# A change to a kernel

A Trainium2 kernel in Tile. Each change is traced through the code before it is run; then its result is given, and at the end why.

## The inputs

From the reference program:

~~~python
D_MODEL = 1024
BATCH = 1
SEQ = 512
DEPTH = 1
D_MIX = D_MODEL
D_LRU = D_MIX // 2
LRU_BLOCKS = 8
LRU_BLOCK = D_LRU // LRU_BLOCKS
CONV_WIDTH = 4
LRU_C = 8.0
N_HEADS = 8
N_KV_HEADS = 2
GQA_GROUP = N_HEADS // N_KV_HEADS
HEAD_DIM = (D_MIX - D_LRU) // N_HEADS
D_ATTN = N_HEADS * HEAD_DIM
WINDOW = 128
BLOCK_Q = 128
D_FF = 2816
RMS_EPS = 1e-6
D_IN = 2 * D_LRU + (N_HEADS + 2 * N_KV_HEADS) * HEAD_DIM
MASK_VALUE = -1e30
kernel_name = "hybrid_rglru_swa_sink_macaron"
_drawn_inputs = setup_inputs
def setup_inputs(seed: int = 0) -> dict:
    key = jax.random.key(seed)
    ks = jax.random.split(key, 32)
    f32 = jnp.float32
    def nrm(k, shape, scale):
        return jax.random.normal(k, shape, f32) * scale
    def gain(k, n):
        return 1.0 + 0.05 * jax.random.normal(k, (DEPTH, n), f32)
    u = jax.random.uniform(ks[13], (DEPTH, D_LRU), f32, 0.9, 0.999)
    return {
        "x": jax.random.normal(ks[0], (BATCH, SEQ, D_MODEL), f32),
        "ffn1_pre_g": gain(ks[1], D_MODEL),
        "ffn1_w_gu": nrm(ks[2], (DEPTH, D_MODEL, 2 * D_FF), D_MODEL ** -0.5),
        "ffn1_w_down": nrm(ks[3], (DEPTH, D_FF, D_MODEL), D_FF ** -0.5),
        "ffn1_post_g": gain(ks[4], D_MODEL),
        "mix_pre_g": gain(ks[5], D_MODEL),
        "w_in": nrm(ks[6], (DEPTH, D_MODEL, D_IN), D_MODEL ** -0.5),
        "conv_w": nrm(ks[7], (DEPTH, CONV_WIDTH, D_LRU), CONV_WIDTH ** -0.5),
        "conv_b": nrm(ks[8], (DEPTH, D_LRU), 0.01),
        "w_rg": nrm(ks[9], (DEPTH, LRU_BLOCKS, LRU_BLOCK, LRU_BLOCK), LRU_BLOCK ** -0.5),
        "b_rg": nrm(ks[10], (DEPTH, D_LRU), 0.01),
        "w_ig": nrm(ks[11], (DEPTH, LRU_BLOCKS, LRU_BLOCK, LRU_BLOCK), LRU_BLOCK ** -0.5),
        "b_ig": nrm(ks[12], (DEPTH, D_LRU), 0.01),
        "lru_lambda": jnp.log(u) - jnp.log1p(-u),
        "sinks": nrm(ks[14], (DEPTH, N_HEADS), 1.0),
        "g_lru_out": gain(ks[15], D_LRU),
        "g_attn_out": gain(ks[16], D_ATTN),
        "w_o": nrm(ks[17], (DEPTH, D_MIX, D_MODEL), D_MIX ** -0.5),
        "mix_post_g": gain(ks[18], D_MODEL),
        "ffn2_pre_g": gain(ks[19], D_MODEL),
        "ffn2_w_gu": nrm(ks[20], (DEPTH, D_MODEL, 2 * D_FF), D_MODEL ** -0.5),
        "ffn2_w_down": nrm(ks[21], (DEPTH, D_FF, D_MODEL), D_FF ** -0.5),
        "ffn2_post_g": gain(ks[22], D_MODEL),
    }
def setup_inputs(seed=0):
    import zlib
    import numpy as np
    out = dict(_drawn_inputs(seed))
    spreads = {}
    factors = {'conv_b': 2.778, 'b_rg': 39.638, 'b_ig': 28.127, 'ffn2_post_g': 3.582}
    for name, (base, spread) in spreads.items():
        noise = np.random.default_rng([zlib.crc32(name.encode()), seed]).standard_normal(out[name].shape)
        drawn = base * np.exp(spread * noise) if base else spread * noise
        out[name] = __import__('jax').numpy.asarray(drawn.astype(out[name].dtype))
    for name, factor in factors.items():
        out[name] = (out[name] * factor).astype(out[name].dtype)
    return out
~~~

## The kernel

This version passes the check below. Parts that the changes do not touch are left out, as marked.

~~~python
from contextlib import ExitStack
import concourse.bass as bass
import concourse.tile as tile
from concourse import mybir
from concourse.masks import make_identity
from concourse._compat import with_exitstack
F32 = mybir.dt.float32
F32R = mybir.dt.float32r
U8 = mybir.dt.uint8
AF = mybir.ActivationFunctionType
ALU = mybir.AluOpType
AX = mybir.AxisListType
P = 128
T = 512
NB = T // P
D = 1024
KD = D // P
F = 2816
FC = F // P
C = 512
KC = C // P
HD = 64
# ... lines 23 to 29 stand in the diff
CLASSIC1, CLASSIC2 = 4, 6
SEVEN_DOWN1, SEVEN_DOWN2 = (4, 16), (6, 18)
PUMPS = [(2, 1)] * 8 + [(1, 1), (1, 0), (4, 0)]
FILLS = {1: 4, 2: 5, 4: 5, 5: 5, 7: 5}
WARM = 6
AHEAD = 4
LATE = 3
ROWS = [
    ("ffn1_post_g", KD), ("mix_pre_g", KD), ("mix_post_g", KD), ("ffn2_pre_g", KD),
    ("conv_w", 4 * KC), ("conv_b", KC), ("b_rg", KC), ("b_ig", KC), ("lru_lambda", KC),
    ("g_lru_out", KC), ("g_attn_out", KC),
]
class Weights:
    def __init__(self):
        self.raws, self.tiles, self.left, self.units = [], {}, [], []
        self.loaded = self.rounded = self.split = self.taken = 0
        self.ready, self.todo, self.owed = {}, [], []
    def raw(self, load):
        self.raws.append(load)
        self.left.append(0)
        return len(self.raws) - 1
    def unit(self, raw, cast, low, pre=None):
        self.units.append((raw, cast, low, pre))
        self.left[raw] += 1
    def load(self, n=1):
        for _ in range(n):
            self.load_one()
    def load_one(self):
        if self.loaded < len(self.raws):
            self.tiles[self.loaded] = self.raws[self.loaded]()
            self.loaded += 1
    def round(self):
        if self.rounded < len(self.units):
            raw, cast, _, pre = self.units[self.rounded]
            if pre:
                pre()
            self.ready[self.rounded] = cast(self.tiles[raw])
            self.rounded += 1
    def fill(self, n, early=False):
        while self.split < min(self.taken + n, len(self.units)):
            if self.rounded == self.split:
                self.round()
            raw, _, low, _ = self.units[self.split]
            low(self.tiles[raw], *self.ready[self.split])
            self.split += 1
            self.left[raw] -= 1
            if not self.left[raw]:
                if self.owed:
                    self.owed.pop(0)()
# ... lines 79 to 82 left out
    def later(self, n, fn, *args):
        self.todo.append((self.taken + n, fn, args))
    def take(self, ahead=AHEAD):
        self.fill(1 + ahead, ahead >= AHEAD)
        self.taken += 1
        todo, self.todo = self.todo, []
        for i, fn, args in todo:
            if i <= self.taken:
                fn(*args)
            else:
                self.todo.append((i, fn, args))
        return self.ready.pop(self.taken - 1)
@with_exitstack
def tile_layer(ctx: ExitStack, tc: tile.TileContext, out: bass.AP, **ins: bass.AP):
    nc = tc.nc
    pe, dve, act, pool, sync = nc.tensor, nc.vector, nc.scalar, nc.gpsimd, nc.sync
    const = ctx.enter_context(tc.tile_pool(name="const", bufs=1))
    big = ctx.enter_context(tc.tile_pool(name="big", bufs=1))
    wpool = ctx.enter_context(tc.tile_pool(name="wpool", bufs=1))
    tmp = ctx.enter_context(tc.tile_pool(name="tmp", bufs=2))
    small = ctx.enter_context(tc.tile_pool(name="small", bufs=4))
    psum = ctx.enter_context(tc.tile_pool(name="psum", bufs=8, space=bass.MemoryType.PSUM))
    hbm = ctx.enter_context(tc.tile_pool(name="hbm", bufs=1, space=bass.MemoryType.DRAM))
    E = mybir.EngineType
    ctx.enter_context(tc.manual_schedule(engines={E.PE, E.DVE, E.Activation, E.Pool, E.SP}))
    ALL = slice(0, T)
    HALF = [slice(0, T // 2), slice(T // 2, T)]
    HALF_D = [slice(0, T), slice(T, D)]
    def bank(name):
# ... lines 112 to 117 stand in the diff
    w1, w2, w_in, w_o = ins["ffn1_w_gu"], ins["ffn2_w_gu"], ins["w_in"], ins["w_o"]
    def load_raw(srcs, nk, w, name):
        raw = wpool.tile([P, nk * w], F32, tag="raw", name=f"raw_{name}", bufs=NRAW).rearrange("p (k c) -> p k c", k=nk)
        o = 0
        for src in srcs:
            n = src.shape[1]
            sync.dma_start(raw[:, :, o:o + n], src.rearrange("(k p) c -> p k c", p=P))
# ... lines 125 to 137 left out
    def w_tiles(nk, c, name):
        return (wpool.tile([P, nk, c], F32R, tag="whi", name=f"whi_{name}", bufs=NWS),
                wpool.tile([P, nk, c], F32R, tag="wlo", name=f"wlo_{name}", bufs=NWS))
    def add_unit(r, part, nk, c, name, low=dve):
        def two(t, like):
            return t.rearrange("p k (i d) -> p k i d", i=2) if len(like.shape) == 4 else t
        def cast(raw):
            x, (hi, lo) = part(raw), w_tiles(nk, c, name)
            for ks in shared.parts if low is shared else [slice(0, nk)]:
                act.copy(two(hi, x)[:, ks], x[:, ks])
            return hi, lo
        def take_low(raw, hi, lo):
            x = part(raw)
# ... lines 151 to 155 left out
    def add_cols(src, c, nk, name, r0=0, low=(dve, dve)):
        return add_pair([src[0, r0 * P:(r0 + nk) * P, c * P:(c + 2) * P]], nk, f"{name}{c}_", low)
# ... lines 158 to 163 left out
    def add_quad(w_gu, f, name):
        half = slice(0, D // 2), slice(D // 2, D)
        srcs = [[w_gu[0, ks, o + f * P:o + (f + 2) * P] for o in (0, F)] for ks in half]
        rx, ry = (W.raw(lambda i=i: load_raw(srcs[i], 4, 4 * P, f"{name}{'xy'[i]}{f}_")) for i in range(2))
        gate, up = slice(0, 2 * P), slice(2 * P, 4 * P)
        a, c, b, d = (rx, gate), (rx, up), (ry, gate), (ry, up)
        def of(block):
            return W.tiles[block[0]][:, :, block[1]]
        def unit(block, n, pre=None):
            def cast(raw):
                assert ry < W.loaded
                hi, lo = w_tiles(4, 2 * P, f"{name}{n}{f}_")
# ... lines 176 to 189 left out
    def add_octo(w_gu, f, name):
        def srcs(half, q):
            r = half * (D // 2) + q * 2 * P
            return [w_gu[0, r:r + 2 * P, o + f * P:o + (f + 4) * P] for o in (0, F)]
        rx, ry = ([W.raw(lambda half=half, q=q: load_raw(srcs(half, q), 2, 8 * P, f"{name}{'xy'[half]}{f}{q}_")) for q in range(2)] for half in range(2))
        gate, up = slice(0, T), slice(T, 2 * T)
        def of(block):
            return W.tiles[block[0]][:, :, block[1]]
        def unit(block, n, pre=None):
            def cast(raw):
                hi, lo = w_tiles(2, T, f"{name}{n}{f}_")
# ... lines 201 to 216 left out
    def add_seven_down(wd, f, name):
        rx, ry = (W.raw(lambda i=i: load_raw([wd[0, (f + k) * P:(f + k + 2) * P, HALF_D[i]] for k in (0, 2)], 2, D, f"{name}{'yx'[i]}d{f}_")) for i in (1, 0))
        first, second = HALF_D
        b11, b21, b12, b22 = (ry, first), (ry, second), (rx, first), (rx, second)
# ... lines 221 to 245 left out
    for g, (f0, f1) in enumerate(GROUPS1):
# ... lines 247 to 284 left out
    for f0, f1 in GROUPS2:
# ... lines 286 to 341 left out
    half_g = const.tile([P, KD], F32, name="half_g")
    nsink = const.tile([P, 8], F32, name="nsink")
    def colrange(name):
        lo, n = col_of[name]
# ... lines 346 to 348 left out
    def make_cols():
# ... lines 350 to 352 left out
        dve.tensor_scalar(half_g, colrange("ffn1_post_g"), 0.5, None, op0=ALU.mult)
        dve.tensor_scalar(nsink, sinks, -1.0, None, op0=ALU.mult)
    def mm3(ps, w, k, x, start, stop):
        (hi, lo), (xh, xl) = w, x
        pe.matmul(ps, hi[:, k, :], xh, start=start, stop=False)
        pe.matmul(ps, hi[:, k, :], xl, start=False, stop=False)
        pe.matmul(ps, lo[:, k, :], xh, start=False, stop=stop)
# ... lines 360 to 367 left out
    def k_high(ws, banks, xs, sl, ks):
        for k in ks:
            xh = xs[k][0][:, sl]
            for (hi, lo), ps in zip(ws, banks):
                pe.matmul(ps[:, sl], hi[:, k, :], xh, start=k == 0, stop=False)
                pe.matmul(ps[:, sl], lo[:, k, :], xh, start=False, stop=False)
    def k_low(ws, banks, xs, sl):
        n = len(xs)
        for (hi, lo), ps in zip(ws, banks):
# ... lines 377 to 382 left out
    class InvRms:
        def __init__(self, accs, mean, half, name, eps=eps):
            self.accs, self.mean, self.half, self.name, self.eps = accs, mean, half, name, eps
        def stats(self):
            self.ps = ps = bank(f"rms_{self.name}")
            for i in range(2):
                b = 2 * self.half + i
# ... lines 390 to 404 left out
    def stream():
        xs = [wpool.tile([P, 4 * T], F32, tag="raw", name=f"xT{i}", bufs=NRAW) for i in range(2)]
        return xs, [x[:, c * T:(c + 1) * T] for x in xs for c in range(4)]
    x_tiles, xT = stream()
    xT_hbm = [hbm.tile([P, 4 * T], F32, name=f"xT_hbm{i}") for i in range(2)]
    def x_parts(name):
        return [(t2k(f"xh_{name}{c}", F32R), t2k(f"xl_{name}{c}", F32R)) for c in range(KD)]
# ... lines 412 to 415 left out
    class Next:
        def __init__(self, name, pre=None, gain=None, dealt=False):
# ... lines 418 to 421 left out
            self.acc = tmp.tile([P, T], F32, tag="acc", name=f"acc_n{name}", bufs=3)
            self.rms = [InvRms([self.acc], mean_d, h, f"n{name}{h}") for h in range(2)]
            self.R = None
# ... lines 425 to 428 left out
        def sum_squares(self, h):
            sl = HALF[h]
            for c in range(KD):
                if c == 0:
                    act.activation(self.acc[:, sl], xT[c][:, sl], AF.Square)
                else:
                    sq = square(xT[c][:, sl], sl, f"n{self.name}{c}{h}")
                    (dve if h else pool).tensor_add(self.acc[:, sl], self.acc[:, sl], sq)
        def stats(self):
            for h in range(2):
                self.rms[h].stats()
        def spread(self):
            if self.R is None:
                self.R = big.tile([P, T], F32, tag="R", name=f"R_{self.name}")
                for h in range(2):
                    act.copy(self.R[:, HALF[h]], self.rms[h].spread())
# ... lines 445 to 452 stand in the diff
                dve.scalar_tensor_tensor(x.rearrange("p (b t) -> p b t", b=NB) if self.dealt else x, dealt(xT[c]), self.gain(c), dealt(self.R), op0=ALU.mult, op1=ALU.mult)
            act.copy(b11[:, l], xa[:, l])
            dve.tensor_sub(t13[:, l], xa[:, r], xa[:, l])
            dve.tensor_sub(t13[:, r], xb[:, r], xa[:, r])
            dve.tensor_sub(t24[:, l], xb[:, r], t13[:, l])
            dve.tensor_sub(t24[:, r], xb[:, l], t24[:, l])
            for h, x in zip(highs, (xb, t13, t24)):
                act.copy(h, x)
            self.made = n, xa, b11, highs, (xb, t13, t24)
        def lows(self, k):
            n, xa, b11, highs, xs = self.made
            l, r = HALF
            dve.tensor_sub(b11[:, r], xa[:, l], b11.bitcast(F32)[:, l])
            self.t["b11", k] = b11[:, l], b11[:, r]
            for s, h, x, names in zip(("b2", "t13", "t24"), highs, xs, (("b21", "b22"), ("t1", "t3"), ("t2", "t4"))):
                lo = t2k(f"{s}l_{n}", F32R)
# ... lines 469 to 471 left out
    class Residual:
        def __init__(self, name, gain):
            self.name, self.gain, self.two = name, gain, False
            self.ys = [None] * KD
            self.acc, self.acc2 = (tmp.tile([P, T], F32, tag="acc", name=f"acc{i}_{name}", bufs=3) for i in "ab")
            self.rms = [InvRms([self.acc2], mean_d, h, f"{name}{h}") for h in range(2)]
        def chunk(self, c, ps, part=None, eng=pool, first=None):
            if part is not None:
                (dve.tensor_sub if c >= KD // 2 else dve.tensor_add)(part, ps, part)
            else:
                part = t2k(f"y_{self.name}{c}")
                dve.tensor_copy(part, ps)
            self.ys[c] = part
            self.two = self.two or eng is not pool
            acc = self.acc if eng is pool else self.acc2
            if (c == 0) if first is None else first:
                act.activation(acc, part, AF.Square)
            else:
                eng.tensor_add(acc, acc, square(part, ALL, f"{self.name}{c}"))
        def late(self, c, ps, part, h):
            sl = HALF[h]
            if part is not None:
                self.ys[c] = part
                (dve.tensor_sub if c >= KD // 2 else dve.tensor_add)(part[:, sl], ps[:, sl], part[:, sl])
            else:
                if self.ys[c] is None:
                    self.ys[c] = t2k(f"y_{self.name}{c}")
                dve.tensor_copy(self.ys[c][:, sl], ps[:, sl])
        def late_square(self, c, h):
            self.sq = square(self.ys[c][:, HALF[h]], HALF[h], f"{self.name}{c}{h}")
        def late_add(self, h, first):
            sl = HALF[h]
            if first and not self.two:
                dve.tensor_add(self.acc2[:, sl], self.acc[:, sl], self.sq)
                return
            if first:
                dve.tensor_add(self.acc2[:, sl], self.acc2[:, sl], self.acc[:, sl])
            dve.tensor_add(self.acc2[:, sl], self.acc2[:, sl], self.sq)
        def scale(self, c, h, bc):
            y = self.ys[c][:, HALF[h]]
            dve.scalar_tensor_tensor(y, y, self.gain(c), bc, op0=ALU.mult, op1=ALU.mult)
        def add(self, c, h):
            sl = HALF[h]
            (pool if c % 2 else dve).tensor_add(xT[c][:, sl], self.ys[c][:, sl], xT[c][:, sl])
    def boundary(res, late, xs, parts, nxt, name):
        for i, (c, w) in enumerate(late):
            b = product(w, xs, HALF[0], f"{name}y{c}0")
            res.late(c, b, parts and parts[c], 0)
            res.late_square(c, 0)
            res.late_add(0, i == 0)
            W.fill((2, 3, 3)[i])
        def steps(ks, h, bc):
            for k in ks:
                res.scale(k, h, bc)
            for k in ks:
                res.add(k, h)
# ... lines 528 to 530 left out
        def spread(h):
            bcs[h] = res.rms[h].spread()
# ... lines 533 to 536 left out
        hooks = [{}, {n // 2: res.rms[0].stats, n // 2 + 1: lambda: W.fill(4)}, {0: spread_a}]
        for i, (c, w) in enumerate(late):
            b = product(w, xs, HALF[1], f"{name}y{c}1", hooks[i])
            if i == LATE - 1:
                for k in (2, 3):
                    res.scale(k, 0, bcs[0])
                res.add(2, 0)
                res.add(3, 0)
                res.late_add(1, False)
            res.late(c, b, parts and parts[c], 1)
            if i == LATE - 1:
                nxt.high(2, 0)
            res.late_square(c, 1)
            if i == 0:
                res.late_add(1, True)
        res.scale(4, 0, bcs[0])
# ... lines 553 to 560 left out
        banks = [bank(f"{name}n{i}") for i in range(4)]
# ... lines 562 to 585 left out
    class Hidden:
# ... lines 587 to 612 left out
        def form(self, name, x):
            self.high(name, x)
            self.low(name)
        def seven_left(self, f, x, second):
            self.blocks[second, 0] = x
            self.form("a12" if second else "a11", x)
        def seven_right(self, f, x, second):
            self.blocks[second, 1] = x
            a11, a21 = self.blocks[0, 0], self.blocks[0, 1]
            if not second:
                s3 = wt(f"s3{self.name}{f}")
                dve.tensor_sub(s3, a11, a21)
                self.form("s3", s3)
                return
            a12, a22 = self.blocks[1, 0], x
            s1, s2, s4 = (wt(f"{s}{self.name}{f}") for s in ("s1", "s2", "s4"))
            dve.tensor_sub(s1, a22, a21)
            dve.scalar_tensor_tensor(s2, s1, -1.0, a11, op0=ALU.mult, op1=ALU.subtract)
            for name, y in (("a22", a22), ("s1", s1), ("s2", s2)):
                W.later(1, self.high, name, y)
            def last_sum():
                dve.scalar_tensor_tensor(s4, s2, -1.0, a12, op0=ALU.mult, op1=ALU.subtract)
                self.high("s4", s4)
                self.low("s1")
            self.steps = [lambda: self.low("s2"), last_sum, lambda: self.low("s4"), lambda: self.low("a22")]
        def quad(self, f, last, ahead, seven_down=False, beside=lambda i: None):
            n = f"{self.name}{f}"
            l, r = HALF
            hs = None if seven_down else [(t2k(f"hh{n}{j}", F32R), t2k(f"hl{n}{j}", F32R)) for j in range(2)]
            def seven(b, form, first, ahead=AHEAD):
                hi, lo = W.take(ahead)
                for j in range(2):
                    o, js = b[:, HALF[j]], slice(j * P, (j + 1) * P)
                    for k in range(4):
                        xh, xl = self.nxt.t[form, k]
                        for i, (w, x) in enumerate(((hi, xh), (hi, xl), (lo, xh))):
                            pe.matmul(o, w[:, k, js], x, start=first and i + j + k == 0, stop=k == 3 and i == 2, skip_group_check=True)
            def low_parts(x, h):
                if seven_down:
                    (self.seven_right if h else self.seven_left)(f, x, last)
                    return
                def own(t):
                    return t.rearrange("p (t b) -> p b t", b=NB)[:, 2 * h:2 * h + 2] if self.nxt.dealt else t[:, HALF[h]]
# ... lines 656 to 662 left out
            def last_half():
                dve.tensor_mul(g1, g1, u4)
            A, D, B = (bank(f"{s}{n}") for s in "adb")
            p1, p7, u4 = (wt(f"{s}{n}") for s in ("p1", "p7", "u4"))
            u2, g1 = ((t2k if seven_down else wt)(f"{s}{n}") for s in ("u2", "g1"))
            seven(A, "b11", True)
# ... lines 669 to 673 left out
            act.copy(u2, A)
# ... lines 675 to 683 left out
            dve.tensor_add(u2, u2, D)
            dve.tensor_mul(u2, p1, u2)
            W.later(1, low_parts, u2, 0)
            beside(5)
            seven(A, "b22", False, ahead)
            act.activation(g1, A, AF.Silu)
            if last:
                last_half()
                low_parts(g1, 1)
            else:
                W.later(1, last_half)
                W.later(2, low_parts, g1, 1)
            if not seven_down:
                for j in range(2):
                    self.hs[f + j] = hs[j]
        def octo(self, f, beside):
# ... lines 700 to 703 left out
            h_hbm = hbm.tile([4 * P, T], F32, name=f"h_{n}")
            def seven(b, form, first, i):
                for q in range(2):
                    hi, lo = W.take()
                    for tb in range(2):
                        blk = slice(tb * P, (tb + 1) * P)
                        for k in range(2):
                            xh, xl = self.nxt.t[form, 2 * q + k]
                            for j, (x, w) in enumerate(((xh, hi), (xl, hi), (xh, lo))):
# ... lines 713 to 717 left out
            def turned(xs, h):
                for tb, x in enumerate(xs):
                    dve.transpose(z.rearrange("p (j n b) -> p b j n", n=32, b=NB)[:, 2 * h + tb], x.rearrange("p (j n) -> p j n", n=32))
                def put():
                    for i in range(4):
                        sync.dma_start(h_hbm[:, i * P:(i + 1) * P].rearrange("(j a) n -> a j n", a=32), z[32 * i:32 * (i + 1)].rearrange("p (j n) -> p j n", n=P))
                if h:
# ... lines 725 to 734 stand in the diff
            seven(A, "b11", True, 0)
            each(act.copy, B, A)
            seven(Dd, "t3", True, 1)
            each(act.copy, p7, Dd)
            seven(A, "t2", False, 2)
            each(act.copy, u2, A)
# ... lines 741 to 746 left out
            each(add, u2, Dd)
            each(mul, u2, p1)
            W.later(1, turned, u2, 0)
            seven(A, "b22", False, 6)
            each(silu, g1, A)
            W.later(1, each, mul, g1, u4)
            W.later(1, turned, g1, 1)
            return h_hbm
# ... lines 755 to 763 stand in the diff
                self.seven_left(f, x[0, 0], 0)
            return {2: [fetch], 3.5: [begin], 4.5: [lambda: self.seven_right(f, x[0, 1], 0)], 5: [lambda: self.seven_left(f, x[1, 0], 1)],
                    5.5: [lambda: self.seven_right(f, x[1, 1], 1)], 6: [lambda: self.steps.pop(0)()]}
        def fetched(self, f, h_hbm):
            for c in range(f, f + 4):
                x = t2k(f"hx{self.name}{c}")
                sync.dma_start(x, h_hbm[(c - f) * P:(c - f + 1) * P])
                self.u[c] = x
        def classic(self, n, banks, extra, ahead=AHEAD):
            xs, nxt = self.nxt.xs, self.nxt
            extra = dict(extra)
            def beside(i):
                for fn, k in extra.get(i, ()):
                    fn(k)
            for f in range(2, n):
                pg = product(W.take(ahead), xs, name=f"pg{self.name}{f}", hooks={4: nxt.stats} if f == 2 and nxt.R is None else {})
# ... lines 780 to 794 left out
                pu = product(W.take(ahead), xs, name=f"pu{self.name}{f}")
# ... lines 796 to 800 left out
            return [self.hs.pop(f) for f in range(n)]
        def chunks(self, f0, f1, ahead=AHEAD):
            for f in range(f0, f1, 2):
                self.quad(f, f == f1 - 2, ahead if f == f1 - 2 else AHEAD)
            return [self.hs.pop(f) for f in range(f0, f1)]
        def last_chunks(self, f, h_hbm, extra):
            self.fetched(f, h_hbm)
            todo = list(range(f, f + 4))
            self.quad(f + 4, True, AHEAD, beside=lambda i: (extra.get(i, lambda: None)(), self.split(todo.pop(0)) if i > 1 else None))
            return [self.hs.pop(c) for c in range(f, f + 6)]
        def seven_forms(self, f):
            self.forms, self.blocks = {}, {}
            for i in (0, 1):
                self.quad(f + 2 * i, i, AHEAD, True)
            return self.forms
    def seven_down(hid, f, one, part, forms=None):
        forms = forms or hid.seven_forms(f)
        A, B, Dd, E_ = ([bank(f"y{s}{hid.name}{f}{i}") for i in range(2)] for s in "abde")
        for banks, form, blocks in ((A, "a11", []), (Dd, "s3", [(1, 1)]), (B, "a12", [(0, 0)]), (A, "s2", [(1, 0)]),
                                    (E_, "s4", [(0, 1)]), (Dd, "a22", [(1, 0)]), (A, "s1", [(1, 1), (0, 1)])):
            one(banks, W.take(), forms[form], form in ("a11", "s3", "s4"))
            if form == "a11":
                for i in range(2):
                    act.copy(B[i], A[i])
            if hid.steps:
                hid.steps.pop(0)()
            for i in range(2 if form != "a11" else 0):
                st = t2k("stage")
                act.copy(st, banks[i])
                for half, dh in blocks:
                    o = part(half, dh, i)
                    pool.dma_start(o, st.rearrange("p (a b) -> p a b", a=2) if len(o.shape) == 3 else st, accum_op=ALU.add)
    n1 = Next("a", gain=lambda c: g1[:, c:c + 1], dealt=True)
    ssx = const.tile([P, 2 * NB], F32, name="ssx")
    g1 = const.tile([P, KD], F32, name="g1")
    def turn_early():
        tp = [bank(f"xtp{c}0") for c in (0, 2)]
        for i in range(2):
# ... lines 839 to 849 left out
    def turned_high(h, c, tp, eng=act):
        for j in range(2):
            x, g = n1.xs[c + j], g1[:, c + j:c + j + 1]
            if eng is act:
# ... lines 854 to 856 left out
    def turned_low(h, c, tp):
        for j in range(2):
            x_low(n1.xs[c + j], tp[:, HALF[j]], g1[:, c + j:c + j + 1], HALF[h])
# ... lines 860 to 864 left out
        (hi, lo), sl = ws[j], slice(4 * i, 4 * i + 4)
        return hi[:, sl, :], lo[:, sl, :], first_raw[(0, F)[j], i]
    def first_hi(j, i):
        hi, lo, raw = piece(j, i)
        act.copy(hi, raw)
    def first_lo(j, i, eng=dve):
        hi, lo, raw = piece(j, i)
        eng.tensor_sub(lo, raw, hi.bitcast(F32))
    class InvRmsX(InvRms):
        def early(self):
            b = 4 * self.half
# ... lines 876 to 890 left out
    dve.tensor_copy(g1, g1_ps[:, :KD])
    spin(6)
    banks = [bank(f"a_first{i}") for i in range(4)]
    def passes(js, ks, part=0, xpart=0, stop=False):
        for j in js:
            for k in ks:
                pe.matmul(banks[j][:, HALF[0]], ws[j][part][:, k, :], n1.xs[k][xpart][:, HALF[0]],
                          start=k == 0 and part == xpart, stop=stop and k == KD - 1)
# ... lines 899 to 924 left out
    ws += [W.take(0) for _ in range(2)]
# ... lines 926 to 930 left out
    for b in range(NB):
# ... lines 932 to 947 left out
    n1.sums(0)
# ... lines 949 to 951 left out
    n1.sums(1)
    n1.lows(1)
    make_cols()
    def decay_factor():
        lam = colrange("lru_lambda")
        def s4(name):
            return const.tile([P, KC], F32, name=name)
        nabs = s4("nabs")
        dve.tensor_scalar(nabs, lam, -1.0, None, op0=ALU.mult)
        dve.tensor_tensor(nabs, nabs, lam, op=ALU.min)
        z = s4("z")
        act.activation(z, nabs, AF.Exp)
        s = s4("s")
# ... lines 965 to 967 left out
        s2 = s4("s2")
        dve.tensor_mul(s2, s, s)
        q = s4("q")
# ... lines 971 to 974 left out
        ka = s4("ka")
        dve.tensor_scalar(ka, lam, 0.0, LRU_C, op0=ALU.min, op1=ALU.mult)
        dve.scalar_tensor_tensor(ka, q, -2.0 * LRU_C, ka, op0=ALU.mult, op1=ALU.add)
        nka = s4("nka")
        dve.tensor_scalar(nka, ka, -1.0, None, op0=ALU.mult)
        return ka, nka
    gw, home = {}, []
    v4 = lambda t: t.rearrange("p (a b) -> p a b", a=NB)
    up8 = t2k("up8", U8).rearrange("p (a b) -> p a b", a=NB)
    up8f = up8.rearrange("p a b -> p (a b)")
    def load_gates():
        for nm in ("w_rg", "w_ig"):
            t = t2k(f"bd_{nm}").rearrange("p (a b) -> p a b", a=KC)
            pool.memset(t, 0.0)
            src = ins[nm][0].rearrange("(c j) i o -> j i c o", j=2)
            for j in range(2):
# ... lines 991 to 1003 stand in the diff
        pool.affine_select(v4(upf), v4(neg), pattern=[[0, NB], [1, P]], base=0, channel_multiplier=-1, compare_op=ALU.is_gt, fill=0.0)
        pool.memset(neg, MASK_VALUE)
# ... lines 1006 to 1012 stand in the diff
    def by_channels(banks, w, h, first):
        (hi, lo), (hh, hl_) = w, h
        for m in range(4):
            o, ms = banks[m // 2][:, HALF[m % 2]], slice(m * P, (m + 1) * P)
            for k in range(2):
                js = HALF[k]
                for i, (a, x) in enumerate(((hi, hh), (hi, hl_), (lo, hh))):
                    pe.matmul(o, a[:, k, ms], x[:, js], start=first and i + k + m % 2 == 0, stop=k == 1 and i == 2, skip_group_check=True)
    def lend(tiles):
        for x, h in zip(tiles, xT_hbm):
            pool.dma_start(h, x)
    def give_back():
        tiles, xT[:] = stream()
        for x, h in zip(tiles, xT_hbm):
            pool.dma_start(x, h)
        return tiles
    parts = [None] * KD
    late, h_hbm, decay = [], {}, []
    for g, (f0, f1) in enumerate(GROUPS1):
        if g:
            h_hbm[f0] = hid.octo(f0, hid.seven_forms_of(before, h_hbm[before]) if g > 1 else {2: [lambda: decay.append(decay_factor())]})
            if g > 1:
                seven_down(hid, before, by_channels, lambda half, dh, i: in_hbm[2 * dh + i][:, half], hid.forms)
            if f1 == FC:
                W.owed = [lambda: None] * 2
            before = f0
            if f1 < FC:
                continue
            xs = hid.last_chunks(f0, h_hbm[f0], {})
            ka, nka = decay[0]
# ... lines 1043 to 1048 stand in the diff
        for c in range(KD):
            if f1 == FC and c == 0:
                load_gates()
            if f1 == FC and c == 0:
                neg = masks()
            if f1 == FC and c == 1:
                for i in range(5, KD):
                    parts[i] = t2k(f"yp_a{i}")
                    sync.dma_start(in_halves(parts[i]), in_hbm[i // 2][:, :, i % 2])
            if f1 == FC and c == 1:
                preload(AF.Sqrt)
                x_tiles[:] = give_back()
            if f1 == FC and c == 3:
                split_gates()
            if f1 == FC and c >= KD - LATE:
                late.append((c, W.take(0)))
                W.fill(3)
                continue
            if c == 0:
                two = [W.take(), W.take()]
                pair_banks = [bank(f"ya{g}{i}") for i in range(2)]
                for k, x in enumerate(xs):
                    for w, b in zip(two, pair_banks):
                        mm3(b, w, k, x, k == 0, k == len(xs) - 1)
            b = pair_banks[c] if c < 2 else product(W.take(), xs, name=f"ya{g}{c}")
            if g == 0 and c in (0, 1, 3, 4):
                (n1.sums if c in (0, 3) else n1.lows)(2 + c // 3)
            if g == 0:
                st = t2k("stage")
                act.activation(st, b, AF.Copy, scale=-1.0 if c >= KD // 2 else 1.0)
                pool.dma_start(in_hbm[c // 2][:, :, c % 2], in_halves(st))
                if c == 4:
                    lend(x_tiles)
                    W.load(2)
            else:
                res.chunk(c, b, parts[c])
    mx = Next("mx", "mix_pre_g")
    xl_banks = boundary(res, late, xs, parts, mx, "a")
    def in_product(name, hooks=(), ahead=AHEAD):
        return product(W.take(ahead), mx.xs, name=name, hooks=hooks)
    def scaled(t, b):
        dve.tensor_mul(t, b, R)
        return t
    xcs, th, rs_, us_ = [], [], [], []
    def conv_in(ci, b):
        xp = wt(f"xp{ci}", T + 4)
        dve.memset(xp[:, :4], 0.0)
        dve.tensor_mul(xp[:, 4:], b, R)
        return xp
    def conv(c0, xps):
        for j in range(2):
            ci = c0 + j
            xcs.append(t2k(f"xc{ci}"))
            act.activation(xcs[ci], xps[ci][:, 4:], AF.Identity, bias=col("conv_b", ci), scale=col("conv_w", 3 * KC + ci))
        for w in range(3):
            for j in range(2):
                ci = c0 + j
                dve.scalar_tensor_tensor(xcs[ci], xps[ci][:, 1 + w:1 + w + T], col("conv_w", w * KC + ci), xcs[ci], op0=ALU.mult, op1=ALU.add)
    def lru_gates(ci):
        pr, pi = bank(f"rg{ci}"), bank(f"ig{ci}")
        for ps, nm in ((pr, "w_rg"), (pi, "w_ig")):
            mm3(ps, gw[nm], ci, xc_parts[ci], True, True)
        r = t2k(f"r{ci}")
# ... lines 1112 to 1116 left out
        t = t2k(f"th{ci}")
        act.activation(t, r, AF.Tanh, scale=nka[:, ci:ci + 1])
        rs_.append(r)
        us_.append(u)
        th.append(t)
    xc_parts = {}
    def split_xc(ci):
        xh, xl = wt(f"xch{ci}", T, F32R), wt(f"xcl{ci}", T, F32R)
        act.copy(xh, xcs[ci])
        pool.tensor_sub(xl, xcs[ci], xh.bitcast(F32))
        xc_parts[ci] = xh, xl
    pk = in_product("pk", {4: mx.stats}, 2)
    W.fill(3)
    mx.spread()
    R = mx.R
    xps = [conv_in(ci, b) for ci, b in enumerate(xl_banks)]
    k0, q0 = home[0][:, :P], home[0][:, T:2 * T]
    def in_parts(b, first, name, low=dve):
        x = scaled(wt(name), b)
        dve.tensor_copy(first, x[:, :P])
        xh, xl = t2k(f"{name}h", F32R), t2k(f"{name}l", F32R)
        act.copy(xh, x)
        low.tensor_sub(xl, x, xh.bitcast(F32))
        return xh, xl
    conv(0, xps)
    split_xc(0)
    kT = in_parts(pk, k0, "kT", pool)
    pv = in_product("pv")
    vT = scaled(wt("vT"), pv)
    conv(2, xps)
    qT = []
    for j in range(4):
        b = in_product(f"pq{j}")
        if j < KC - 1:
            split_xc(j + 1)
        lru_gates(j)
        qT.append(in_parts(b, q0[:, j * P:(j + 1) * P], f"qT{j}", deferred if j == 3 else dve))
        if j == 0:
# ... lines 1155 to 1161 stand in the diff
    Gs = {}
    todo = []
    def later(i, fn, *args):
        todo.append((i, fn, args))
    def run_due(i):
        nonlocal todo
        due, todo = [t for t in todo if t[0] <= i], [t for t in todo if t[0] > i]
        for _, fn, args in due:
# ... lines 1170 to 1178 left out
    def gelu_d(ci):
        G = t2k(f"G{ci}")
        dve.scalar_tensor_tensor(G, gqs[ci], 1.0, gts[ci], op0=ALU.add, op1=ALU.mult)
        Gs[ci] = G
    def fill_steps():
        for ci in range(KC):
            w = W.take(2)
# ... lines 1186 to 1190 left out
            if ci < KC - 1:
# ... lines 1192 to 1198 left out
    def pump(n):
        for _ in range(n):
# ... lines 1201 to 1217 left out
    ssq = const.tile([P, NB], F32, name="ssq")
# ... lines 1219 to 1239 left out
    def scores(b, n):
# ... lines 1241 to 1256 left out
        nm = small.tile([P, 4], F32, tag="nm", name=f"nm{b}{n}")
        dve.scalar_tensor_tensor(nm, mx_, -scale, nsink[:, 4 * n:4 * n + 4], op0=ALU.mult, op1=ALU.min)
        es = small.tile([P, 4], F32, tag="es", name=f"es{b}{n}")
        dve.tensor_add(es, nm, sinks[:, 4 * n:4 * n + 4])
        unit[b, n] = heads, nm, es
    def exps(b, n):
        heads, nm, es = unit[b, n]
        dsum = small.tile([P, 4], F32, tag="dsum", name=f"dsum{b}{n}")
        sc = wt(f"sc{b}{n}")
        for j in range(4):
            hs = slice(j * P, (j + 1) * P)
            act.activation(sc[:, hs], heads[j], AF.Exp, bias=nm[:, j:j + 1], scale=scale, accum_out=dsum[:, j:j + 1])
# ... lines 1269 to 1273 left out
    def turn_p(b, n):
# ... lines 1275 to 1282 left out
        if b > 0:
            pp = wt(f"pp{b}{n}")
            pool.affine_select(v4(pp), v4(pa), pattern=[[0, NB], [-1, P]], base=0, channel_multiplier=1, compare_op=ALU.is_gt, fill=0.0)
        pool.affine_select(v4(pa), v4(pa), pattern=[[0, NB], [1, P]], base=0, channel_multiplier=-1, compare_op=ALU.is_ge, fill=0.0)
        unit[b, n] = pa, pp
    def values(b, n):
# ... lines 1289 to 1302 left out
        yn = t2k(f"yn{b}")
        h8 = lambda t: t.rearrange("p (h d) -> p h d", h=8)
        dve.tensor_mul(h8(yn), h8(po), rden.unsqueeze(2).to_broadcast([P, 8, HD]))
        yns.append(yn)
        sum_of = lambda: act.activation(wt(f"junk{b}"), yn, AF.Square, accum_out=ssq[:, b:b + 1])
        if b < NB - 1:
# ... lines 1309 to 1311 left out
    rat = const.tile([P, NB], F32, name="rat")
    def root_rms(bs):
        act.activation(rat[:, bs], ssq[:, bs], AF.Sqrt, bias=eps, scale=1.0 / C)
    def invert_rms(bs):
        dve.reciprocal(rat[:, bs], rat[:, bs])
        for b in range(NB)[bs]:
# ... lines 1318 to 1321 left out
    units = [(b, n) for b in range(NB) for n in range(2)]
    for ci in range(KC):
# ... lines 1324 to 1326 left out
    for now in range(n_units + 2):
# ... lines 1328 to 1343 left out
        if now == 5:
            for ci in range(KC):
                root(ci)
            preload(AF.Exp)
        if now == 6:
            for ci in range(KC):
# ... lines 1350 to 1352 left out
        if now == n_units:
# ... lines 1354 to 1356 left out
            root_rms(slice(0, NB - 1))
    root_rms(slice(NB - 1, NB))
    invert_rms(slice(0, NB - 1))
    invert_rms(slice(NB - 1, NB))
    pump(100)
    ysp = [None] * KD
    scan(1)
    run_due(n_units + 1)
    gelu_b(KC - 2)
    gts[KC - 1] = scaled(wt(f"gt{KC - 1}"), gts[KC - 1])
    tps = [bank(f"atp{ci}") for ci in range(KC)]
    for ci, tp in enumerate(tps):
        for b in range(NB):
            pe.transpose(tp[:, b * P:(b + 1) * P], yns[b][:, ci * P:(ci + 1) * P], ident)
        ysp[ci + KC] = t2k(f"yah{ci}", F32R), t2k(f"yal{ci}", F32R)
        x_high(ysp[ci + KC], tp, col("g_attn_out", ci), ALL)
        if ci == 2:
            gqs[KC - 1] = square(gts[KC - 1], ALL, f"g{KC - 1}", (GC * GA) ** 0.5)
            for i in (0, 1):
                x_low(ysp[i + KC], tps[i], col("g_attn_out", i), ALL)
            gelu_b(KC - 1)
            preload(AF.Exp)
    for ci in (2, 3):
        gelu_c(ci)
    for ci in (2, 3):
        x_low(ysp[ci + KC], tps[ci], col("g_attn_out", ci), ALL)
    accl = tmp.tile([P, T], F32, tag="acc", name="acc_lru", bufs=3)
# ... lines 1384 to 1390 left out
    for ci in (0, 2, 1, 3):
        pool.tensor_mul(hl[ci], hl[ci], Gs[ci] if ci in Gs else gts[ci])
    for ci in (2, 3):
        gated(ci)
    for ci in range(KC):
# ... lines 1396 to 1398 left out
    res = Residual("r2", lambda c: col("mix_post_g", c))
    EARLY = KD - LATE
    def wo_attn(cs):
        ks = range(KC, KD)
        for k in ks:
            for c in cs:
                for part in ws[c]:
                    pe.matmul(banks[c], part[:, k, :], ysp[k][0], start=k == KC and part is ws[c][0], stop=False)
        for c in cs:
            for k in ks:
                pe.matmul(banks[c], ws[c][0][:, k, :], ysp[k][1], start=False, stop=False)
    ws, banks = [], []
    for c in range(EARLY):
        ws.append(W.take(0))
        banks.append(bank(f"wo{c}"))
# ... lines 1414 to 1420 left out
        if c == EARLY - 2:
            bcs = [l.spread() for l in lrms]
            for ci in range(KC):
                for h in range(2):
                    dve.tensor_mul(hl[ci][:, HALF[h]], hl[ci][:, HALF[h]], bcs[h])
                y = t2k(f"ylh{ci}", F32R), t2k(f"yll{ci}", F32R)
                x_high(y, hl[ci], col("g_lru_out", ci), ALL)
                x_low(y, hl[ci], col("g_lru_out", ci), ALL)
                ysp[ci] = y
    for k in (0, 1):
        for c in range(EARLY):
            mm3(banks[c], ws[c], k, ysp[k], False, False)
    for c in range(EARLY):
        for k in (2, 3):
            mm3(banks[c], ws[c], k, ysp[k], False, k == 3)
        res.chunk(c, banks[c], None, pool if c < 3 else dve, c in (0, 3))
        if c == 1:
            W.fill(3)
    late = [(c, W.take(0)) for c in range(EARLY, KD)]
    n2 = Next("f2", "ffn2_pre_g")
    banks = boundary(res, late, ysp, None, n2, "m")
    hid = Hidden("b", n2)
    def mm3_out(ps, h, tb, w, k, cs, start, stop):
        (hh, hl_), (hi, lo) = h, w
# ... lines 1445 to 1449 left out
    def turn_back(c):
        z = t2k(f"z{c}")
# ... lines 1452 to 1455 left out
    parts = {(tb, dh): hbm.tile([P, T], F32, name=f"yp_b{tb}{dh}") for tb in range(NB) for dh in range(2)}
    def by_tokens(banks, w, h, first):
        (hi, lo), (hh, hl_) = w, h
# ... lines 1459 to 1464 left out
    for g, (f0, f1) in enumerate(GROUPS2[:-1]):
        if g:
            if g == 1:
                W.later(4, W.load, 2)
            seven_down(hid, f0, by_tokens, lambda half, dh, i: parts[2 * half + i, dh])
            continue
        turns = [(turn_back, c) for c in range(KD)]
        hs = hid.classic(f1, banks, {2.5: turns[:2], 3: turns[2:4], 3.5: [(n2.sums, 0)], 4: [(n2.lows, 0)] + turns[4:6], 4.5: [(n2.sums, 1)], 5: [(n2.lows, 1)] + turns[6:]}, AHEAD - 1)
        for dh in range(2):
            ybanks = [bank(f"yb{g}{dh}{tb}") for tb in range(NB)]
# ... lines 1475 to 1481 left out
            for tb in range(NB):
                st = t2k("stage")
                act.activation(st, ybanks[tb], AF.Copy, scale=-1.0 if dh else 1.0)
                pool.dma_start(parts[tb, dh], st)
    f0, f1 = GROUPS2[-1]
    in_hbm, parts = parts, {}
    for tb in range(NB):
        for dh in range(2):
# ... lines 1490 to 1494 left out
        x = wpool.tile([P, 2 * D], F32, tag="raw", name=f"x_rows{i}", bufs=NRAW)
# ... lines 1496 to 1500 left out
    for dh in range(2):
# ... lines 1502 to 1510 left out
    for tb in range(NB):
        end = tb == NB - 1
        pieces = [(0, 0, T)] + ([(1, 0, T // 2), (1, T // 2, T)] if end else [(1, 0, T)])
        banks = [bank(f"ybl{tb}{i}") for i in range(len(pieces))]
# ... lines 1515 to 1520 left out
        for i, f in steps:
            dh, c0, c1 = pieces[i]
# ... lines 1523 to 1541 left out
        for i, (dh, c0, c1) in enumerate(pieces):
# ... lines 1543 to 1567 left out
~~~

## The check

Each version is built for the chip and then run in the instruction-level simulator with its race detector on. The run must end, and the outputs must be finite and agree with the reference within bounds. A version can fail by a data race, a semaphore race, a deadlock, NaN or inf, wrong values, a read of memory that it has not written, or a refusal by the build. The simulator fills memory that was never written with NaN and refuses most reads of bytes that still belong to an earlier tile. Tile gives a tile its slot at its first write; tiles of one tag take their slots in the order in which the code first writes them, while other ready work may be reordered; a deadlock over slots is found when the kernel is built. The race detector takes semaphore waits and drains, with what follows from them, as order. Queue order serves between TensorE's matmuls and transposes, except in the row-tile case below; on another engine it does not order a compute instruction's write after an earlier compute instruction's read, whatever the distance. It also counts as data races, when nothing orders them, two engines on one PSUM bank and 32-partition quadrant, reads included; two matmuls from different row tiles of one tiling mode into one bank and quadrant; and two Pool instructions in which different Q7 cores both read or both write the same 16 partitions, the cores being counted from each operand's start partition. A wait on an engine's compute instruction covers its earlier compute instructions. Most reads of SBUF or PSUM bytes last written under another tensor's name are refused, padding included.

## Change 1, to the kernel above

~~~diff
--- before.py
+++ after.py
@@ -23,7 +23,7 @@
 EPS = 1e-6
 LRU_C = 8.0
 MASK_VALUE = -1e30
-NT2K = 42
+NT2K = 38
 NW = 8
 NWS = 6
 NRAW = 5
@@ -112,6 +112,12 @@
         return psum.tile([P, T], F32, tag="bank", name=name)
     def t2k(name, dt=F32):
         return big.tile([P, T], dt, tag="t2k", name=name, bufs=NT2K)
+    spare = []
+    def fours(name, dt):
+        t = big.tile([P, NB * T], dt, tag="z", name=name, bufs=2)
+        return [t[:, i * T:(i + 1) * T] for i in range(NB)]
+    def wide(name):
+        return big.tile([P, NB * T], F32, tag="z", name=name, bufs=2)
     def wt(name, w=T, dt=F32):
         return tmp.tile([P, w], dt, tag="w", name=name, bufs=NW)
     W = Weights()
@@ -445,8 +451,11 @@
         def sums(self, k):
             n = f"{self.name}{k}"
             xa, xb, t13, t24 = (wt(f"{s}_{n}") for s in ("xa", "xb", "ta", "tb"))
-            b11 = t2k(f"b11_{n}", F32R)
-            highs = [t2k(f"{s}h_{n}", F32R) for s in ("b2", "t13", "t24")]
+            some = (lambda nm, dt: spare.pop() if spare else t2k(nm, dt)) if self.name != "a" else t2k
+            if self.name != "a" and k < 2:
+                spare.extend(fours(f"sums{k}", F32R))
+            b11 = some(f"b11_{n}", F32R)
+            highs = [some(f"{s}h_{n}", F32R) for s in ("b2", "t13", "t24")]
             l, r = HALF
             dealt = (lambda t: t.rearrange("p (t b) -> p b t", b=NB)) if self.dealt else lambda t: t
             for x, c in ((xa, k), (xb, k + 4)):
@@ -725,10 +734,10 @@
                     W.later(1, put)
             def pair(make, name):
                 return [make(f"{name}{n}{tb}") for tb in range(2)]
-            z = big.tile([P, NB * T], F32, tag="z", name=f"z{n}", bufs=1)
+            z = wide(f"z{n}")
             A, Dd, B = (pair(bank, s) for s in "adb")
             p1, p7, u4 = (pair(wt, s) for s in ("p1", "p7", "u4"))
-            u2, g1 = (pair(t2k, s) for s in ("u2", "g1"))
+            u2, g1 = pair(lambda nm: tmp.tile([P, T], F32, tag="acc", name=nm, bufs=3), "u2"), pair(t2k, "g1")
             silu = lambda o, x: act.activation(o, x, AF.Silu)
             add = lambda o, x: dve.tensor_add(o, o, x)
             mul = lambda o, x: dve.tensor_mul(o, o, x)
@@ -755,9 +764,10 @@
         def seven_forms_of(self, f, h_hbm):
             x = {}
             def fetch():
+                z = wide(f"hx{self.name}{f}")
                 for s in range(2):
                     for h in range(2):
-                        x[s, h] = t2k(f"hx{self.name}{f}{s}{h}")
+                        x[s, h] = z[:, (2 * s + h) * T:(2 * s + h + 1) * T]
                         sync.dma_start(x[s, h].rearrange("p (j n) -> p j n", j=2), h_hbm[2 * s * P:2 * (s + 1) * P, HALF[h]].rearrange("(j p) n -> p j n", p=P))
             def begin():
                 self.forms, self.blocks = {}, {}
@@ -991,13 +1001,14 @@
                 sync.dma_start(t[j * HD:(j + 1) * HD, :, j * HD:(j + 1) * HD], src[j])
             gw[nm] = t
     def split_gates():
+        tiles = fours("gates", F32R)
         for nm, w in gw.items():
-            hi, lo = (t2k(f"{p}_{nm}", F32R).rearrange("p (a b) -> p a b", a=KC) for p in ("hi", "lo"))
+            hi, lo = (tiles.pop().rearrange("p (a b) -> p a b", a=KC) for _ in range(2))
             act.copy(hi, w)
             pool.tensor_sub(lo, w, hi.bitcast(F32))
             gw[nm] = hi, lo
     def masks():
-        home.append(big.tile([P, NB * T], F32, tag="z", name="home", bufs=1))
+        home.append(wide("home"))
         neg = home[0][:, 2 * T:3 * T]
         upf = wt("upf")
         pool.memset(neg, 1.0)
@@ -1006,7 +1017,6 @@
         dve.tensor_copy(up8f, upf)
         return neg
     hid = Hidden("a", n1)
-    res = Residual("r1", lambda c: half_g[:, c:c + 1])
     in_hbm = [hbm.tile([P, 2, 2, T // 2], F32, name=f"yp_a{i}") for i in range(KD // 2)]
     def in_halves(t):
         return t.rearrange("p (a b) -> p a b", a=2)
@@ -1043,6 +1053,7 @@
         else:
             xs = hid.classic(f1, banks, {})
         if f1 == FC:
+            res = Residual("r1", lambda c: half_g[:, c:c + 1])
             for c in range(5):
                 parts[c] = t2k(f"yp_a{c}")
                 sync.dma_start(in_halves(parts[c]), in_hbm[c // 2][:, :, c % 2])
@@ -1155,7 +1166,7 @@
             vt = bank("vt")
             for b in range(NB):
                 pe.transpose(vt[:, b * P:(b + 1) * P], vT[:, b * P:(b + 1) * P], ident)
-            v = t2k("v")
+            v = home[0][:, 3 * T:]
             dve.tensor_copy(v, vt)
     preload(AF.Exp)
     GC, GA = 0.7978845608028654, 0.044715
~~~

### Trace

1. Hunks, in order.
- `NT2K` 42 to 38: four fewer [128, 512] 4-byte slots under tag "t2k".
- `spare`, `fours`, `wide`: [P, 2048] 4-byte tiles under tag "z", now `bufs=2`.
- `sums`: for names other than "a" and k < 2, `b11` and three `highs` become quarters of a "z" tile.
- `octo`: `z` through `wide`; the `u2` pair moves to tag "acc" (bufs 3); the `g1` pair stays in t2k.
- `fetch`: four `hx` blocks become quarters of one "z" tile.
- `split_gates`: four hi/lo gate tiles become quarters of a "z" tile. `masks`: `home` through `wide`.
- `res = Residual("r1")` moves to the `f1 == FC` branch.
- `v` moves from t2k to `home[0][:, 3 * T:]`.

2. Space. "z" grows by 2048 * 4 = 8192 bytes per partition; "t2k" shrinks by 4 * 512 * 4 = 8192. "acc" stays at three 2 KiB slots. The net is 0 bytes, so there is no new space question.

3. Who holds the two "z" slots? The group list is left out; `SEVEN_DOWN1 = (4, 16)` with octo's width of four suggests starts 4, 8, 12, 16. First writes then run z4, hx4, z8, hx8, z12, hx12, z16, home, gates, sums0, sums1. z8 replaces z4, whose last reader is `put`, queued two takes after octo 4. hx8 replaces hx4. The hx4 blocks are read by `seven_left`, `seven_right` and two of the four `steps` (`last_sum` and the low of a22); of the steps, one is popped at beside 6, the other three in `seven_down` ("if hid.steps: hid.steps.pop(0)()"). `seven_down(hid, before, ...)` stands before the next octo, so its readers precede the next `fetch`. No instruction needs a later z tile in order to free an earlier one.

4. Home and gates. `masks()` writes `neg` at c == 0 and `split_gates()` writes at c == 3. Both z16 (its `put` falls among the seven takes of `seven_down`) and hx12 are finished. Would a third z tile be needed while home and gates both live? `sums` is the only other taker. `mx` is "mx", hence not "a", but no printed line calls `mx.sums`. The printed calls for f2 are `n2.sums` in `classic`, after attention has read home and `lru_gates` has read the gates. sums0 and sums1 then take the two slots. That suspicion closes.

5. Count of `spare`. sums(0) extends by 4 and pops `b11` plus 3 highs = 4, leaving 0; sums(1) likewise. k = 2, 3 fall back to t2k. For "a", `some` is `t2k`, with the same `(name, dt)` signature. `b11.bitcast(F32)[:, l]` in `lows` now acts on a slice; `piece` and `first_lo` already bitcast a sliced AP, and the element size is equal. The F32R operands of `sums` and `lows` are still written by `act.copy` or DVE into F32R tiles.

6. The "acc" tag. Each octo needs two `u2` slots. They are first written by `each(act.copy, u2, A)`, last written by `each(mul, u2, p1)`, and last read by `turned(u2, 0)` one take after that, on DVE. The next octo's pair finds one free slot and one released long before. Afterwards r1 `acc`, `acc2` and mx `acc` make three; the `u2` tiles are dead by then. `res` is not read before the FC branch: group 0 writes `stage`, and middle groups `continue`. The `u2` contents are full [P, 512] copies, so nothing unwritten is transposed.

7. Does t2k with 38 suffice in the first classic? n1.xs holds 16, sums and lows 0 and 1 hold 2 * (1 + 3 + 3) = 14, and four hidden chunks hold 8. That is 38 if all were live at once, exactly the limit. `sums(2)` comes at c == 0 of the down product, when the classic products have released xs. The omitted lines could hold a further temporary; the printed ones show none.

8. Octo phase. n1.t holds 28. By beside 6 the forms, if their omitted `high` and `low` use t2k, are a11, s3, a12, s2 (8) plus the highs of a22 and s1 (2): 38. `g1` asks for two more, 40 in all. Is this a cycle? The `silu` on ACT would wait for two releases. The a11 matmuls in `seven_down` can give them: their weights were cast and split `AHEAD = 4` units earlier, before `silu`, and their two banks are the ones left beside octo's six. TensorE therefore runs a11 without waiting for `silu`, and a11's two tiles come free. Then 36 + 2 = 38. `g1` goes after its transposes on DVE, before `last_sum` asks for s4 high and s1 low. No cycle on the printed lines, though with no margin. In the old form hx (2 live) made this 42 of 42 without such a wait.

9. Last chunks. `fetched` takes 4 while 28 forms live; splits add 2 each as `b11` and later forms die. The omitted `split` prevents an exact total; 28 + 4 = 32 leaves 6 at the start, and consumed forms release 4 after the first product.

10. Boundary "a": xs 12, ys 8, mx.xs 16 and `up8` 1 make 37 of 38; the gates' four have left for z. Boundary "m": ysp 16, ys 8, n2.xs 16 make 40. Could that lock? The last late product is emitted before `nxt.high(2, 0)`, so before it only a few highs exist: 24 plus those. After it ysp is released by matmuls that need no later tile. It closes.

11. f2 classic: xs 16, hs 12 and lows 6 make 34 at most, since `b11` and highs sit in z; `turn_back` adds transient ones. The old total was 42 of 42, so this got looser. Later, n2.t costs 20 in t2k instead of 28.

12. `v` in home. Columns 1536 to 2047 are written by `dve.tensor_copy(v, vt)` from a PSUM bank, which VectorE may read (the Trainium skill's PSUM page). The printed home users are `k0` (0:128), `q0` (512:1024) and `neg` (1024:1536); none overlaps. `values` is left out, but it reads `v` after this write, under the name home.

13. Engine legality. The new operands are SBUF slices of the same width; `fetch` still rearranges the free dim only, and dim 0 stays the partitions. No DMA or Pool instruction gains a PSUM operand.

14. Weighing. No race, unwritten read or space fault appears. The riskiest access is the first write of `g1` under 38 slots; the early casting by `take` and the two spare banks, which let a11 retire, close it. The first classic, 38 of 38 if all are live at once, is the second tight point. A deadlock is the residual risk; the forecast is that the build and run succeed.

Verdict before the run: it passes the check (chance of passing: 75 in 100).

### Result

The version deadlocked.

~~~text
DeadlockException: Deadlock detected!
Tile raw_wo6__4817 (needed by I-4818, InstDMACopy from kernel.py::130) is waiting for a slot of tag 'raw' of pool 'wpool' (bufs=5); all of that tag's slots are held by raw_wo0__4206, raw_wo2__4318, raw_wo4__4486, xT0_3401, xT1_3402.
Tile qT3l_4367 (needed by I-4405, InstTensorTensor from kernel.py::137) is waiting for a slot of tag 't2k' of pool 'big' (bufs=38); all of that tag's slots are held by kTh_4090, kTl_4091, qT0h_4195, qT0l_4196, qT1h_4258, qT1l_4259, qT2h_4313, qT2l_4314, qT3h_4366, r0_4185, r1_4248, r2_4303, r3_4356, th0_4190, th1_4253, th2_4308, th3_4361, up8_588, xc0_4073, xc1_4075, xc2_4134, xc3_4136, xh_mx0_3504, xh_mx1_3506, xh_mx2_3508, xh_mx3_3510, xh_mx4_3512, xh_mx5_3514, xh_mx6_3516, xh_mx7_3518, xl_mx0_3505, xl_mx1_3507, xl_mx2_3509, xl_mx3_3511, xl_mx4_3513, xl_mx5_3515, xl_mx6_3517, xl_mx7_3519.
If the tiles on a line above must be live at the same time, raise bufs= for their tag or give some of them another tag.
  line 1575, in kernel: with _tile.TileContext(nc) as tc:
~~~

## Trying a fix

The t2k line is the fault: `qT3l` wants a 39th slot. The 38 holders are 16 `mx.xs` tiles, kT's two, seven q parts, four `r`, four `th`, four `xc` and `up8`. The `mx.xs` tiles are likely kept for the products in `fill_steps`, so they do not free a slot in time; the raw line, `raw_wo6`, is likely downstream. `NT2K = 38` set it off: moving the gates and `v` lowers nothing here, because the gates are already dead and `v` comes later. With `qT3l`, plus `yn0` and `yn1` before `mx.xs` ends, t2k would need 41. A repair must take three or more tiles out without adding SBUF. The gates' z slot is idle from the matmuls of `lru_gates(3)` until `sums0`; its quarters can hold `r3`, `th3`, `yn0` and `yn1`, all float32.

~~~diff
--- before.py
+++ after.py
@@ -1120,5 +1120,7 @@
         for ps, nm in ((pr, "w_rg"), (pi, "w_ig")):
             mm3(ps, gw[nm], ci, xc_parts[ci], True, True)
-        r = t2k(f"r{ci}")
+        if ci == KC - 1:
+            held.extend(fours("late", F32))
+        r = held.pop() if held else t2k(f"r{ci}")
         act.activation(r, pr, AF.Sigmoid, bias=col("b_rg", ci))
         ig = wt(f"ig{ci}")
@@ -1126,5 +1128,5 @@
         u = xcs[ci]
         pool.tensor_mul(u, ig, u)
-        t = t2k(f"th{ci}")
+        t = held.pop() if held else t2k(f"th{ci}")
         act.activation(t, r, AF.Tanh, scale=nka[:, ci:ci + 1])
         rs_.append(r)
@@ -1132,4 +1134,5 @@
         th.append(t)
     xc_parts = {}
+    held = []
     def split_xc(ci):
         xh, xl = wt(f"xch{ci}", T, F32R), wt(f"xcl{ci}", T, F32R)
@@ -1312,5 +1315,5 @@
         rden = small.tile([P, 8], F32, tag="rden", name=f"rden{b}")
         dve.reciprocal(rden, unit[b])
-        yn = t2k(f"yn{b}")
+        yn = held.pop() if held else t2k(f"yn{b}")
         h8 = lambda t: t.rearrange("p (h d) -> p h d", h=8)
         dve.tensor_mul(h8(yn), h8(po), rden.unsqueeze(2).to_broadcast([P, 8, HD]))
~~~

At `qT3l` the t2k count becomes 37 of 38, and `yn0` and `yn1` add none. The new z tile waits only for the gate matmuls emitted before `r3`, so it closes no cycle, and its last printed readers, the transposes into `tps`, precede `n2.sums`. SBUF does not grow. The risks are left-out t2k tiles live during attention and the 40 tiles of boundary "m", which the first fault may hide. On balance a pass is likely. Chance of passing: 70 in 100.

The patched version passed the check.

The run confirms that the two waits are gone, not which moved tile was needed; nothing ran on a chip. The patch cures the fault, adds no SBUF and keeps the change; only the z slot stays taken at least until the `tps` transposes; the later readers of `r3` and `th3` stand in left-out lines. "`v` comes later" is false: `if j == 0` writes it before `qT3l`, so its move does save a slot there. The 41, and so "three or more", was guessed from left-out lines.

## Why change 1 failed

The rule is Tile's, and the message applies it: a tag cannot hold more live tiles than its `bufs`. Before the change, the tiles of this point and `v`, which is written in the `j == 0` pass, made 40 of 42. The change took four slots away, while only `v` had left the tag here; the four gate tiles were past their last use in `lru_gates(3)`. The message shows that none of the 38 holders was freed for `qT3l`; most of their later readers stand in left-out lines.

On a chip. The build stops while the instructions are being ordered, so no program exists and nothing reaches a chip.

The trace in hindsight. No step counted the t2k tiles of the projections between boundary "a" and the scores. Step 10 finds 37 of 38 in boundary "a" and jumps from there to boundary "m"; step 11 goes on to the f2 classic. Steps 4 and 12 touch that stretch only for the "z" tiles: who holds the two slots, and whether `v` overlaps other columns of `home`.

The printed lines gave the sum: `xh, xl = t2k(...)` for kT and four qT (10), `xcs.append(t2k(f"xc{ci}"))`, `r = t2k(f"r{ci}")` and `t = t2k(f"th{ci}")` (12), `up8`, and 16 for `mx.xs`: 39 in all, one more than `NT2K`. That total was enough to raise the question of what is freed before `qT3l`.

Step 2 settles space, not the live tiles of each phase. Step 10 credits the gates' move in boundary "a", but it saves nothing once they are dead. Step 14 ranked `g1` as the riskiest write; the message shows no tile of that phase.

To carry over. When a change lowers `bufs` of a shared tag and moves some tiles out, recount the live tiles in every phase that uses the tag, crediting a moved tile only in phases where it was live. Equal bytes overall do not show that each phase still fits.
